# A change to a kernel

A Trainium2 kernel in Tile for eight cores. Each change is traced through the code before it is run; then its result is given, and at the end why.

## The inputs

From the reference program:

~~~python
D_MODEL = 2048
BATCH = 1
SEQ = 512
DEPTH = 1
HEAD_DIM = 128
N_FOX_HEADS = 8
N_NSA_HEADS = 8
N_NSA_KV_HEADS = 2
NSA_GROUP = N_NSA_HEADS // N_NSA_KV_HEADS
FOX_WIDTH = N_FOX_HEADS * HEAD_DIM
NSA_WIDTH = N_NSA_HEADS * HEAD_DIM
NSA_KV_WIDTH = N_NSA_KV_HEADS * HEAD_DIM
MIX_WIDTH = FOX_WIDTH + NSA_WIDTH
N_BRANCH = 3
CMP_BLOCK = 32
CMP_STRIDE = 16
SEL_BLOCK = 64
N_SEL = 8
WINDOW = 512
Q_BLOCK = 128
N_BUCKETS = 32
MAX_DISTANCE = 128
D_FF = -(-(8 * D_MODEL) // (3 * 256)) * 256
N_MOD = 6
IN_SPLITS = (FOX_WIDTH, FOX_WIDTH, FOX_WIDTH, N_FOX_HEADS, NSA_WIDTH,
             N_BRANCH * NSA_KV_WIDTH, N_BRANCH * NSA_KV_WIDTH, N_BRANCH * N_NSA_HEADS)
IN_WIDTH = 3 * FOX_WIDTH + N_FOX_HEADS + NSA_WIDTH + 2 * N_BRANCH * NSA_KV_WIDTH + N_BRANCH * N_NSA_HEADS
SCALE = HEAD_DIM ** -0.5
EPS = 1e-6
NEG = -1e30
FORCE = 1e6
kernel_name = 'hymba_fox_nsa_adaln_block'
_drawn_inputs = setup_float32
def setup_float32(seed: int = 0) -> dict:
    key = jax.random.key(0)
    ks = jax.random.split(key, 20)
    nrm = lambda k, shape, sc: jax.random.normal(k, shape, jnp.float32) * sc
    gain = lambda k, shape: 1.0 + 0.02 * jax.random.normal(k, shape, jnp.float32)
    return {
        'x': nrm(ks[0], (BATCH, SEQ, D_MODEL), 1.0),
        'c': nrm(ks[1], (BATCH, D_MODEL), 1.0),
        'ada_w': nrm(ks[2], (DEPTH, D_MODEL, N_MOD * D_MODEL), 0.02),
        'ada_b': nrm(ks[3], (DEPTH, N_MOD * D_MODEL), 0.02),
        'norm1_gain': gain(ks[4], (DEPTH, D_MODEL)),
        'norm2_gain': gain(ks[5], (DEPTH, D_MODEL)),
        'w_in': nrm(ks[6], (DEPTH, D_MODEL, IN_WIDTH), D_MODEL ** -0.5),
        'fox_f_bias': jax.random.uniform(ks[7], (DEPTH, N_FOX_HEADS), jnp.float32, 1.0, 4.0),
        'fox_q_gain': gain(ks[8], (DEPTH, HEAD_DIM)),
        'fox_k_gain': gain(ks[9], (DEPTH, HEAD_DIM)),
        'nsa_q_gain': gain(ks[10], (DEPTH, HEAD_DIM)),
        'nsa_k_gain': gain(ks[11], (DEPTH, N_BRANCH, HEAD_DIM)),
        'nsa_cmp_pos': nrm(ks[12], (DEPTH, 2, CMP_BLOCK, HEAD_DIM), 0.1),
        'nsa_cmp_w1': nrm(ks[13], (DEPTH, 2, CMP_BLOCK * HEAD_DIM, HEAD_DIM), (CMP_BLOCK * HEAD_DIM) ** -0.5),
        'nsa_cmp_w2': nrm(ks[14], (DEPTH, 2, HEAD_DIM, HEAD_DIM), HEAD_DIM ** -0.5),
        'rel_bias': nrm(ks[15], (N_BUCKETS, N_NSA_HEADS), 0.1),
        'mix_out_gain': gain(ks[16], (DEPTH, MIX_WIDTH)),
        'w_out': nrm(ks[17], (DEPTH, MIX_WIDTH, D_MODEL), MIX_WIDTH ** -0.5),
        'ffn_w_gate': nrm(ks[18], (DEPTH, D_MODEL, D_FF), D_MODEL ** -0.5),
        'ffn_w_up': nrm(jax.random.fold_in(ks[18], 1), (DEPTH, D_MODEL, D_FF), D_MODEL ** -0.5),
        'ffn_w_down': nrm(ks[19], (DEPTH, D_FF, D_MODEL), D_FF ** -0.5),
    }
def setup_float32(seed=0):
    import zlib
    import numpy as np
    out = dict(_drawn_inputs(seed))
    spreads = {}
    factors = {'norm1_gain': 7.249,
     'norm2_gain': 4.745,
     'fox_q_gain': 8.0,
     'fox_k_gain': 8.0,
     'nsa_q_gain': 8.0,
     'nsa_k_gain': 8.0,
     'rel_bias': 6.188,
     'mix_out_gain': 5.473}
    for name, (base, spread) in spreads.items():
        noise = np.random.default_rng([zlib.crc32(name.encode()), seed]).standard_normal(out[name].shape)
        drawn = base * np.exp(spread * noise) if base else spread * noise
        out[name] = jnp.asarray(drawn.astype(out[name].dtype))
    for name, factor in factors.items():
        out[name] = (out[name] * factor).astype(out[name].dtype)
    return out
def setup_inputs():
    return {k: jnp.asarray(v).astype(jnp.bfloat16) for k, v in setup_float32(0).items()}
~~~

## The kernel

This version passes the check below.

~~~python
import math
import ml_dtypes
import numpy as np
import concourse.bass as bass
from concourse import mybir
F32 = mybir.dt.float32
BF = mybir.dt.bfloat16
FH = mybir.dt.float16
ALU = mybir.AluOpType
ACT = mybir.ActivationFunctionType
AX = mybir.AxisListType
ET = mybir.EngineType
GROUPS = [list(range(8))]
D = 2048
S = 512
KT = 16
NT = 4
NCMP = 31
FFC = 704
EPS = 1e-6
NEG = -1e30
SCALE = 128 ** -0.5
CORES = ("core_a", "core_b", "hbm")
def input_shard_spec():
    return {
        "w_out": (None, None, CORES),
        "ffn_w_gate": (None, None, CORES),
        "ffn_w_up": (None, None, CORES),
        "ffn_w_down": (None, CORES, None),
    }
def _consts():
    eye = np.eye(128, dtype=np.float32)
    upper = np.triu(np.ones((128, 128), np.float32))
    a31 = np.zeros((128, 32), np.float32)
    a31[:NCMP, :NCMP] = np.eye(NCMP)[::-1]
    return np.concatenate([eye, eye[::-1], -eye, -upper, (1 - upper) * np.float32(NEG), a31], 1).astype(ml_dtypes.bfloat16)
def _bias_select():
    d = np.arange(-511, 513)
    n = np.maximum(d, 0)
    nf = np.maximum(n, 1).astype(np.float32)
    large = 16 + (np.log(nf / np.float32(16)) / math.log(8.0) * 16).astype(np.int32)
    b = np.where(n < 16, n, np.minimum(large, 31))
    t = np.zeros((33, 1024), np.float32)
    t[b, np.arange(1024)] += 1.0
    t[31, :] -= 1.0
    t[:, d < 0] = 0.0
    t[32, d < 0] = NEG
    return t
def kernel(tc, ins, outs):
    nc = tc.nc
    out = outs[0]
    with (
        tc.sbuf_pool(name="const", bufs=1) as cp,
        tc.sbuf_pool(name="wts", bufs=1) as wp,
        tc.sbuf_pool(name="work", bufs=2) as wk,
        tc.tile_pool(name="dram", bufs=1, space=bass.MemoryType.DRAM) as dp,
        tc.psum_pool(name="psum", bufs=8) as pp,
    ):
        with tc.manual_schedule(engines={ET.PE, ET.Activation, ET.DVE, ET.SP, ET.Pool}):
            _body(tc, nc, ins, out, cp, wp, wk, dp, pp)
SYNC = mybir.DependencyInfo(mybir.DependencyClass.Sync, mybir.DependencyReason.DATA)
def _body(tc, nc, ins, out, cp, wp, wk, dp, pp):
    V, A, G, T = nc.vector, nc.scalar, nc.gpsimd, nc.tensor
    pid = nc.partition_id()
    def ps(shape, dt=F32):
        return pp.tile(shape, dt, name="ps", tag="ps")
    queue = []
    win = [6.0]
    def load(tile, src, eng=None, us=0.4, after=None):
        ins_ = (eng or nc.sync).dma_start(out=tile, in_=src)
        if eng is None:
            if after is not None:
                tc.add_manual_dep(ins_.ins, after.ins.name, SYNC, reason="load order")
            total = 0.0
            for name, t in reversed(queue):
                if total > win[0]:
                    tc.add_manual_dep(ins_.ins, name, SYNC, reason="load throttle")
                    break
                total += t
            queue.append((ins_.ins.name, us))
        return ins_
    def allgather(dst, src, pattern, stream, rearrange=False):
        with tc.collective(replica_groups=GROUPS, shared_outs=[dst], sems=1, stream=stream) as cc:
            (recv,) = cc.sems
            kw = {"rearrange": pattern} if rearrange else {"repeat": pattern}
            inc = cc.remote_dma_broadcast_einops(dst, src, remote_sem=recv, **kw)
            cc.wait_inc(recv, inc, acquire=[dst])
    A.preload_act_table_set("natural_log_exp_and_others")
    cT = cp.tile([128, KT], BF, name="cT")
    load(cT[:], ins["c"][0].rearrange("(p k) -> p k", k=KT), nc.scalar)
    consts = cp.tile([128, 5 * 128 + 32], BF, name="consts")
    load(consts[:], nc.inline_tensor(_consts(), name="c_all")[:], nc.scalar)
    ident = consts[:, 0:128]
    anti = consts[:, 128:256]
    nident = consts[:, 256:384]
    maskT = consts[:, 512:640]
    anti31 = consts[0:NCMP, 640:640 + NCMP]
    adav = ins["ada_w"][0].rearrange("(p k) (v c) -> p k v c", k=KT, v=6)
    ada = {}
    def ada_load(v, a, b):
        if v not in ada:
            ada[v] = wp.tile([128, KT, 256], BF, name=f"ada{v}", tag="ada", bufs=3)
        load(ada[v][:, a:b], adav[:, a:b, v, bass.ds(pid * 256, 256)], us=0.2 * (b - a))
    xt = [wp.tile([128, D], BF, name=f"xt{i}", tag="x", bufs=4) for i in range(NT)]
    def x_load(i):
        load(xt[i][:], ins["x"][0, i * 128:(i + 1) * 128, :], us=1.6)
    prow = cp.tile([30, 128], BF, name="prow")
    adabv = ins["ada_b"][0].rearrange("(v c) -> v c", v=6)
    load(prow[0:12, :], adabv[:, bass.ds(pid * 256, 256)].rearrange("v (j p) -> v j p", p=128), nc.scalar)
    load(prow[12:28, :], ins["norm1_gain"][0].rearrange("(k p) -> k p", p=128), nc.scalar)
    load(prow[28:30, :], ins["norm2_gain"][0, bass.ds(pid * 256, 256)].rearrange("(j p) -> j p", p=128), nc.scalar)
    sel = wk.tile([33, 1024], BF, name="sel", tag="k4", bufs=4)
    load(sel[:], nc.inline_tensor(_bias_select().astype(ml_dtypes.bfloat16), name="c_sel")[:], G)
    rb = cp.tile([33, 1], BF, name="rb")
    V.memset(rb[:], 1.0)
    load(rb[0:32, :], ins["rel_bias"][:, bass.ds(pid, 1)], G)
    jd = (pid % 4) * 32
    posd = cp.tile([32, 2, 32], BF, name="posd")
    prog = cp.tile([8, 128], BF, name="prog")
    load(prog[0:1, :], ins["fox_q_gain"][:], G)
    load(prog[1:2, :], ins["fox_k_gain"][:], G)
    load(prog[2:3, :], ins["nsa_q_gain"][:], G)
    load(prog[3:6, :], ins["nsa_k_gain"][0], G)
    for n in range(2):
        load(prog[6 + n:7 + n, :], ins["mix_out_gain"][:, bass.ds(pid * 128 + n * 1024, 128)], G)
    fb = cp.tile([128, 1], BF, name="fb")
    load(fb[:], ins["fox_f_bias"][0, bass.ds(pid, 1)].partition_broadcast(128), G)
    for k in (0, 8):
        ada_load(1, k, k + 8)
        ada_load(0, k, k + 8)
    for i in range(NT):
        x_load(i)
    w_in = ins["w_in"][0]
    wi = wp.tile([128, KT, 708], BF, name="wi", tag="big", bufs=2)
    def wload(c0, base, width, step, after=None):
        for h in range(2 if width > 64 else 1):
            ks = slice(0, KT) if width <= 64 else slice(h * 8, h * 8 + 8)
            load(wi[:, ks, c0:c0 + width],
                 w_in[ks.start * 128:ks.stop * 128, bass.ds(pid * step + base, width)].rearrange("(k p) c -> p k c", p=128),
                 us=0.9 if width <= 64 else 1.45, after=after)
    wload(384, 4104 + 256, 32, 32)
    wload(416, 4104 + 512, 32, 32)
    onesm = cp.tile([128, 128], BF, name="onesm")
    V.memset(onesm[:], 1.0 / 128)
    onesN = cp.tile([128, 128], F32, name="onesN")
    V.memset(onesN[:], -1.0)
    epst = cp.tile([128, 1], F32, name="epst")
    V.memset(epst[:], EPS)
    def rsqrt(dst, src, scale):
        A.activation(dst, src, ACT.Ln, scale=scale, bias=epst[0:dst.shape[0], :])
        A.activation(dst, dst, ACT.Exp, scale=-0.5)
    def sigmoid_into(dst, src, shape):
        t = wk.tile(shape, F32, name="sg", tag=f"sg{shape[-1]}")
        V.tensor_scalar(t[:], src, -1.0, 80.0, ALU.mult, ALU.min)
        A.activation(t[:], t[:], ACT.Exp)
        V.tensor_scalar(t[:], t[:], 1.0, None, ALU.add)
        V.reciprocal(dst, t[:])
    csil = cp.tile([128, KT], FH, name="csil")
    csg = cp.tile([128, KT], F32, name="csg")
    sigmoid_into(csg[:], cT[:], [128, KT])
    V.tensor_tensor(csil[:], csg[:], cT[:], ALU.mult)
    identf = cp.tile([128, 128], F32, name="identf")
    V.tensor_copy(identf[:], ident)
    triN = cp.tile([128, 128], F32, name="triN")
    V.tensor_copy(triN[:], consts[:, 384:512])
    identh = cp.tile([128, 128], FH, name="identh")
    V.tensor_copy(identh[:], ident)
    def mod_part(p, vs, k0, k1):
        for n, v in enumerate(vs):
            for j in range(2):
                for k in range(k0, k1):
                    T.matmul(p[:, 2 * n + j:2 * n + j + 1], lhsT=ada[v][:, k, j * 128:(j + 1) * 128], rhs=csil[:, k:k + 1],
                             start=(k == 0 and n == 0 and j == 0), stop=(k == KT - 1 and n == len(vs) - 1 and j == 1),
                             skip_group_check=True)
    dgs = []
    rxs = []
    def norm_ssq(i):
        ssx = wk.tile([128, 2], F32, name="ssx", tag="ssx")
        junk = wk.tile([128, 1024], BF, name="junk", tag="k4", bufs=4)
        A.activation(junk[:], xt[i][:, 0:1024], ACT.Square, accum_out=ssx[:, 0:1])
        junk2 = wk.tile([128, 1024], BF, name="junk2", tag="k4", bufs=4)
        V.scalar_tensor_tensor(junk2[:], xt[i][:, 1024:], 1.0, xt[i][:, 1024:], ALU.mult, ALU.mult, accum_out=ssx[:, 1:2])
        rx = cp.tile([128, 1], F32, name=f"rx{i}")
        V.tensor_tensor(rx[:], ssx[:, 0:1], ssx[:, 1:2], ALU.add)
        rxs.append(rx)
    def norm_diag(i):
        rsqrt(rxs[i][:], rxs[i][:], 1.0 / D)
        dg = cp.tile([128, 128], FH, name=f"dg{i}")
        V.tensor_scalar(dg[:], ident, rxs[i][:], None, ALU.mult)
        dgs.append(dg)
    PRE = 5
    xps = {}
    def transpose_x(i, k):
        if k not in xps:
            xps[k] = ps([128, S])
        T.matmul(xps[k][:, i * 128:(i + 1) * 128], lhsT=xt[i][:, k * 128:(k + 1) * 128], rhs=dgs[i][:], start=True, stop=True)
    pm = ps([128, 4])
    mod_part(pm, (1, 0), 0, 8)
    pp_ = ps([128, 64], BF)
    T.transpose(pp_[:, 0:30], prow[:], ident[0:30, 0:30])
    pcol = cp.tile([128, 38], F32, name="pcol")
    V.tensor_copy(pcol[:, 0:30], pp_[:, 0:30])
    adab = pcol[:, 0:12].rearrange("p (v j) -> p v j", j=2)
    g1T = pcol[:, 12:28]
    g2T = pcol[:, 28:30]
    gqf = pcol[:, 30:36]
    mgT = pcol[:, 36:38]
    trow = cp.tile([1, 1024], BF, name="trow")
    mod_part(pm, (1, 0), 8, 16)
    modm = cp.tile([128, 2, 2], F32, name="modm")
    for n, v in enumerate((1, 0)):
        modi = V.tensor_tensor(modm[:, n], pm[:, 2 * n:2 * n + 2], adab[:, v, :], ALU.add)
    mods = cp.tile([128, 8, 4], F32, name="mods")
    allgather(mods[:], modm[:].rearrange("p a b -> p (a b)"), "R p f -> S p R f", "mods")
    for n in range(2):
        p = ps([1, 512])
        T.matmul(p[:], lhsT=rb[:], rhs=sel[:, n * 512:(n + 1) * 512], start=True, stop=True)
        A.activation(trow[:, n * 512:(n + 1) * 512], p[:], ACT.Copy)
    T.transpose(pp_[:, 30:38], prog[:], ident[0:8, 0:8])
    V.tensor_copy(pcol[:, 30:38], pp_[:, 30:38])
    V.tensor_scalar(gqf[:, 0:1], gqf[:, 0:1], SCALE, None, ALU.mult)
    V.tensor_scalar(gqf[:, 2:3], gqf[:, 2:3], SCALE, None, ALU.mult)
    norm_ssq(0)
    for i in range(NT):
        if i + 1 < NT:
            norm_ssq(i + 1)
        norm_diag(i)
        for k in range(PRE):
            transpose_x(i, k)
    win[0] = 3.4
    td = dp.tile([1, 1024], BF, name="td")
    tda = td[:]
    bT = cp.tile([128, 256], BF, name="bT")
    bcT = cp.tile([32, S], BF, name="bcT")
    load(td[:], trow[:], after=modi, us=0.1)
    wload(448, 4104, 32, 32)
    wload(480, 4872, 32, 32)
    load(posd[:], ins["nsa_cmp_pos"][0].rearrange("a l d -> d a l")[bass.ds(jd, 32)], us=0.9)
    w1 = cp.tile([128, 2, 8, 128], BF, name="w1")
    w1v = ins["nsa_cmp_w1"][0].rearrange("a (l q d) o -> a q d l o", q=4, d=128)
    for a in range(2):
        for q in range(4):
            load(w1[32 * q:32 * q + 32, a], w1v[a, q, bass.ds(jd, 32)])
    wload(0, 0, 128, 128)
    load(bT[:], bass.AP(tda.tensor, tda.offset + 384, [[1, 128], [1, 256]]), us=0.2)
    load(bcT[:], bass.AP(tda.tensor, tda.offset, [[16, 32], [1, S]]), us=0.1)
    wload(128, 1024, 128, 128)
    wload(512, 2048, 128, 128)
    wload(640, 4872 + 256, 32, 32)
    wload(672, 4872 + 512, 32, 32)
    wload(704, 3072, 1, 1)
    wload(705, 5640, 3, 3)
    w2 = cp.tile([128, 2, 128], BF, name="w2")
    load(w2[:], ins["nsa_cmp_w2"][0].rearrange("a d o -> d a o"))
    grp = (pid // 4) * 4
    kvd = dp.tile([8, 64, S], FH, name="kvd")
    kraw = cp.tile([128, 2, S], FH, name="kraw")
    def late_loads():
        for j in range(4):
            load(kraw[32 * j:32 * j + 32], kvd[bass.ds(grp + j, 1)].rearrange("r (b d) t -> d (r b) t", d=32), us=0.2)
        wload(256, 3080, 128, 128)
        tail_loads()
    modv = mods[:].rearrange("p r (v j) -> p v r j", v=2)
    s1 = cp.tile([128, 8, 2], F32, name="s1")
    sh1 = cp.tile([128, 8, 2], F32, name="sh1")
    V.scalar_tensor_tensor(s1[:], modv[:, 0], 1.0, g1T.rearrange("p (r j) -> p r j", j=2), ALU.add, ALU.mult)
    V.tensor_copy(sh1[:], modv[:, 1])
    s1f = s1[:].rearrange("p r j -> p (r j)")
    sh1f = sh1[:].rearrange("p r j -> p (r j)")
    hT = []
    pk = ps([128, S])
    for k in range(KT):
        if k % 4 == 0:
            hq = wp.tile([128, 4, S], FH, name=f"hT{k}", tag="h", bufs=4)
        h = hq[:, k % 4, :]
        if k % 2:
            A.activation(h, xps[k][:], ACT.Identity, scale=s1f[:, k:k + 1], bias=sh1f[:, k:k + 1])
        else:
            V.tensor_scalar(h, xps[k][:], s1f[:, k:k + 1], sh1f[:, k:k + 1], ALU.mult, ALU.add)
        hT.append(h)
        if k + PRE < KT:
            for i in range(NT):
                transpose_x(i, k + PRE)
        T.matmul(pk[:], lhsT=wi[:, k, 384:512], rhs=h, start=(k == 0), stop=(k == KT - 1))
    def projT(m):
        p = ps([128, S])
        for k in range(KT):
            T.matmul(p[:], lhsT=wi[:, k, m * 128:(m + 1) * 128], rhs=hT[k], start=(k == 0), stop=(k == KT - 1))
        return p
    kvm = cp.tile([64, S], FH, name="kvm")
    A.activation(kvm[:], pk[0:64, :], ACT.Copy)
    allgather(kvd[:], kvm[:], "R p c -> S R p c", "k")
    fl = cp.tile([128, 2, 8, 32], FH, name="fl")
    for q in range(4):
        V.tensor_copy(fl[32 * q:32 * q + 32, :, :, NCMP], posd[:].rearrange("d a (l q) -> d a l q", q=4)[:, :, :, q])
    for a in range(2):
        src = pk[64 + 32 * a:96 + 32 * a, :]
        for q in range(4):
            w = bass.AP(src.tensor, src.offset + q, [src.ap[0], [4, 8], [16, NCMP]])
            if q % 2:
                A.activation(fl[32 * q:32 * q + 32, a, :, 0:NCMP], w, ACT.Copy)
            else:
                V.tensor_copy(fl[32 * q:32 * q + 32, a, :, 0:NCMP], w)
    qkT = {}
    def rms_a(src, n):
        sq = wk.tile([128, n], BF, name="sq", tag=f"sq{n}")
        A.activation(sq[:], src, ACT.Square)
        return sq
    def rms_b(sq, src, g, n, dst):
        p = ps([128, n])
        T.matmul(p[:], lhsT=onesm[:], rhs=sq[:], start=True, stop=True)
        r = wk.tile([128, n], F32, name="rr", tag=f"rr{n}")
        rsqrt(r[:], p[:], 1.0)
        V.scalar_tensor_tensor(dst, src, gqf[:, g:g + 1], r[:], ALU.mult, ALU.mult)
    def rms_tile(nm):
        qkT[nm] = cp.tile([128, S], FH, name=nm)
        return qkT[nm][:]
    wo = wp.tile([128, KT, 256], BF, name="wo")
    xo = cp.tile([128, NT, 256], BF, name="xo")
    wgu = []
    wd = []
    def tail_loads():
        win[0] = 1.0
        def rows(t, nm, k0, k1, cols=None, per=4, us=1.0):
            v = ins[nm][0].rearrange("(k p) c -> p k c", p=128) if nm != "ffn_w_down" else ins[nm][0, 0:640].rearrange("(k p) c -> p k c", p=128)
            for k in range(k0, k1, per):
                load(t(k, k + per), v[:, k:k + per, cols] if cols else v[:, k:k + per], us=us)
        for v in (2,):
            for k in range(0, 16, 4):
                ada_load(v, k, k + 4)
        rows(lambda a, b: wo[:, a:b], "w_out", 0, 16, us=0.8)
        load(xo[:], ins["x"][0].rearrange("(i p) c -> p i c", p=128)[:, :, bass.ds(pid * 256, 256)], us=0.8)
        for v in (4, 3):
            for k in range(0, 16, 4):
                ada_load(v, k, k + 4)
        for c in range(2):
            wgu.append(wp.tile([128, KT, FFC], BF, name=f"wgu{c}", tag="big", bufs=2))
            for n, nm in enumerate(("ffn_w_gate", "ffn_w_up")):
                rows(lambda a, b: wgu[c][:, a:b, n * 352:n * 352 + 352], nm, 0, 16, slice(c * 352, c * 352 + 352), us=1.1)
            if c == 0:
                for k in range(0, 16, 4):
                    ada_load(5, k, k + 4)
        for q in range(3):
            t = wp.tile([128, 2, D], BF, name=f"wd{q}", tag="ada", bufs=3)
            if q < 2:
                rows(lambda a, b: t[:, a - 2 * q:b - 2 * q], "ffn_w_down", 2 * q, 2 * q + 2, per=1, us=1.6)
            else:
                load(t[:, 0], ins["ffn_w_down"][0, 512:640], us=1.6)
                load(t[0:64, 1], ins["ffn_w_down"][0, 640:704], us=0.8)
            wd.append(t)
    late_loads()
    cm = cp.tile([128, 64], F32, name="cm")
    cg = cp.tile([128, 8, 64], F32, name="cg")
    def compress_part():
        pw = ps([128, 2, 32])
        for a in range(2):
            for l in range(8):
                T.matmul(pw[:, a, :], lhsT=w1[:, a, l, :], rhs=fl[:, a, l, :], start=(l == 0), stop=(l == 7))
        V.tensor_copy(cm[:], pw[:].rearrange("p a c -> p (a c)"))
        allgather(cg[:], cm[:], "R p f -> S p R f", "c")
    vfox = cp.tile([128, NT, 129], BF, name="vfox")
    V.memset(vfox[:, :, 128:129], 1.0)
    vm = cp.tile([128, NT, 64], BF, name="vm")
    gts = cp.tile([128, NT, 4], F32, name="gts")
    def values(i):
        p = ps([128, 196])
        for k in range(KT):
            T.matmul(p[:], lhsT=hT[k][:, i * 128:(i + 1) * 128], rhs=wi[:, k, 512:708], start=(k == 0), stop=(k == KT - 1))
        V.tensor_copy(vm[:, i, :], p[:, 128:192])
        A.activation(vfox[:, i, 0:128], p[:, 0:128], ACT.Copy)
        V.tensor_copy(gts[:, i, :], p[:, 192:196])
    kcT = cp.tile([128, NCMP], FH, name="kcT")
    vc = cp.tile([NCMP, 129], BF, name="vc")
    V.memset(vc[:, 128:129], 1.0)
    ch = cp.tile([128, 2, 32], F32, name="ch")
    hc = cp.tile([128, 2, NCMP], F32, name="hc")
    hid = cp.tile([128, 2, NCMP], FH, name="hid")
    def compress_hidden():
        V.tensor_reduce(ch[:].rearrange("p a c -> p (a c)"), cg[:, bass.ds(grp, 4), :].rearrange("p r f -> p f r"), AX.X, ALU.add)
        V.tensor_tensor(hc[:], ch[:, :, 0:NCMP], ch[:, :, NCMP:32].to_broadcast([128, 2, NCMP]), ALU.add)
        sg = cp.tile([128, 2 * NCMP], F32, name="csg2")
        hf = hc[:].rearrange("p a c -> p (a c)")
        sigmoid_into(sg[:], hf, [128, 2 * NCMP])
        V.tensor_tensor(hid[:].rearrange("p a c -> p (a c)"), hf, sg[:], ALU.mult)
    def compress_out():
        p0 = ps([128, NCMP])
        T.matmul(p0[:], lhsT=w2[:, 0, :], rhs=hid[:, 0, :], start=True, stop=True)
        p1 = ps([NCMP, 128])
        T.matmul(p1[:], lhsT=hid[:, 1, :], rhs=w2[:, 1, :], start=True, stop=True)
        sq = rms_a(p0[:], NCMP)
        A.activation(vc[:, 0:128], p1[:], ACT.Copy)
        return p0, sq
    gate = cp.tile([128, NT, 3], F32, name="gate")
    fbf = cp.tile([128, 1], F32, name="fbf")
    V.tensor_copy(fbf[:], fb[:])
    lf = cp.tile([128, NT], F32, name="lf")
    lp = cp.tile([128, NT], F32, name="lp")
    V.memset(lp[:, 0:1], 0.0)
    nck = cp.tile([128, NT], F32, name="nck")
    nckb = cp.tile([128, S], F32, name="nckb")
    def decay():
        la = cp.tile([128, NT], F32, name="la")
        lz = cp.tile([128, NT], F32, name="lz")
        V.tensor_scalar(lz[:], gts[:, :, 0], fbf[:], None, ALU.add)
        V.tensor_scalar(lf[:], lz[:], 0.0, None, ALU.min)
        V.scalar_tensor_tensor(la[:], lf[:], 2.0, lz[:], ALU.mult, ALU.subtract)
        A.activation(la[:], la[:], ACT.Exp)
        A.activation(la[:], la[:], ACT.Ln, bias=1.0)
        V.tensor_tensor(lf[:], lf[:], la[:], ALU.subtract)
        for b in range(1, NT):
            V.tensor_tensor(lp[:, b:b + 1], lp[:, b - 1:b], lf[:, b - 1:b], ALU.add)
    def gates():
        gsrc = cp.tile([128, 12], F32, name="gsrc")
        V.tensor_copy(gsrc[:].rearrange("p (i g) -> p i g", g=3), gts[:, :, 1:4])
        sigmoid_into(gate[:].rearrange("p i g -> p (i g)"), gsrc[:], [128, 12])
    def decay_col():
        pc = ps([128, NT])
        T.matmul(pc[:], lhsT=triN[:], rhs=lf[:], start=True, stop=False)
        T.matmul(pc[:], lhsT=onesN[:], rhs=lp[:], start=False, stop=True)
        V.tensor_copy(nck[:], pc[:])
    def decay_row():
        pn = ps([128, S])
        for b in range(NT):
            T.matmul(pn[:, b * 128:(b + 1) * 128], lhsT=nck[:, b:b + 1].to_broadcast([128, 128]), rhs=identf[:], start=True, stop=True)
        V.tensor_copy(nckb[:], pn[:])
    vs = cp.tile([128, 2, NT, 129], BF, name="vs")
    V.memset(vs[:, :, :, 128:129], 1.0)
    vall = cp.tile([128, 8, NT * 64], BF, name="vall")
    vav = vall[:].rearrange("p r (i b d) -> p b r i d", i=NT, b=2)
    def group_values(b):
        V.tensor_copy(vs[:, b, :, 0:128].rearrange("p i (r d) -> p r i d", r=4), vav[:, b, bass.ds(grp, 4)])
    pfq = projT(0)
    sqq = rms_a(pfq[:], S)
    compress_part()
    pfk = projT(1)
    sqk = rms_a(pfk[:], S)
    rms_b(sqq, pfq[:], 0, S, rms_tile("fq"))
    values(0)
    rms_b(sqk, pfk[:], 1, S, rms_tile("fk"))
    values(1)
    sks = [rms_a(kraw[:, b, :], S) for b in range(2)]
    values(2)
    for nm, b, g in (("ks", 0, 4), ("kw", 1, 5)):
        rms_b(sks[b], kraw[:, b, :], g, S, rms_tile(nm))
    values(3)
    allgather(vall[:], vm[:].rearrange("p i f -> p (i f)"), "R p f -> S p R f", "v")
    decay()
    pnq = ps([128, S])
    def proj_nq(k0, k1):
        for k in range(k0, k1):
            T.matmul(pnq[:], lhsT=wi[:, k, 256:384], rhs=hT[k], start=(k == 0), stop=(k == KT - 1))
    proj_nq(0, 16)
    sqn = rms_a(pnq[:], S)
    decay_col()
    compress_hidden()
    decay_row()
    rms_b(sqn, pnq[:], 2, S, rms_tile("nq"))
    gates()
    p0, sqc = compress_out()
    gb = cp.tile([128, 2, 256], F32, name="gb")
    def gate_mod(n, v):
        p = ps([128, 2])
        mod_part(p, (v,), 0, KT)
        m = wk.tile([128, 2], F32, name="gm", tag="gm")
        V.tensor_tensor(m[:], p[:], adab[:, v, :], ALU.add)
        p2 = ps([128, 256])
        for j in range(2):
            T.matmul(p2[:, j * 128:(j + 1) * 128], lhsT=m[:, j:j + 1].to_broadcast([128, 128]), rhs=identf[:], start=True, stop=True)
        A.activation(gb[:, n, :], p2[:], ACT.Copy)
    m2 = cp.tile([128, 2, 2], F32, name="m2")
    s2 = cp.tile([128, 2], F32, name="s2")
    def norm2_mod():
        p = ps([128, 4])
        mod_part(p, (3, 4), 0, KT)
        V.tensor_tensor(m2[:].rearrange("p a b -> p (a b)"), p[:], pcol[:, 6:10], ALU.add)
        V.scalar_tensor_tensor(s2[:], m2[:, 1, :], 1.0, g2T, ALU.add, ALU.mult)
    pcT = cp.tile([NCMP, S], FH, name="pcT")
    st = {}
    def cmp_scores():
        psc = ps([128, NT, 32])
        for i in range(NT):
            qi = qkT["nq"][:, i * 128:(i + 1) * 128]
            T.matmul(psc[:, i, 0:NCMP], lhsT=qi, rhs=kcT[:], start=True, stop=False)
            T.matmul(psc[:, i, 0:NCMP], lhsT=bcT[0:NCMP, i * 128:(i + 1) * 128], rhs=anti31, start=False, stop=True)
        pst = ps([NCMP, S])
        T.matmul(pst[:], lhsT=kcT[:], rhs=qkT["nq"][:], start=True, stop=False)
        T.matmul(pst[:], lhsT=anti31, rhs=bcT[0:NCMP, :], start=False, stop=False)
        st["cmp"] = pst
        mc0 = cp.tile([128, NT], F32, name="mc0")
        V.tensor_reduce(mc0[:], psc[:, :, 0:NCMP], AX.X, ALU.max)
        mc = cp.tile([128, NT], BF, name="mc")
        V.tensor_scalar(mc[:], mc0[:], -1e20, None, ALU.max)
        st["mc"] = mc
    def cmp_probs():
        pst, mc = st.pop("cmp"), st.pop("mc")
        for i in range(NT):
            T.matmul(pst[:, i * 128:(i + 1) * 128], lhsT=mc[:, i:i + 1].to_broadcast([128, NCMP]), rhs=nident,
                     start=False, stop=(i == NT - 1))
        A.activation(pcT[:], pst[:], ACT.Exp)
    yall = [wp.tile([128, 8, 130], F32, name=f"yall{i}", tag="x", bufs=4) for i in range(NT)]
    UN = {"fox": ("fq", "fk"), "slc": ("nq", "ks"), "win": ("nq", "kw")}
    def unit_a(i, br):
        q, k = UN[br]
        n = (i + 1) * 128
        qi = qkT[q][:, i * 128:(i + 1) * 128]
        lo = max(0, i - 1) * 128
        p = ps([128, n])
        T.matmul(p[:], lhsT=qi, rhs=qkT[k][:, 0:n], start=True, stop=False)
        m = wk.tile([128, 1], BF, name="m", tag="m", bufs=6)
        if br == "fox":
            T.matmul(p[:, i * 128:n], lhsT=maskT, rhs=ident, start=False, stop=True)
            jk = wk.tile([128, S], F32, name="jk", tag="jk")
            V.tensor_tensor(jk[:, 0:n], p[:], nckb[:, 0:n], ALU.add)
            V.tensor_reduce(m[:], jk[:, 0:n], AX.X, ALU.max)
        else:
            if i:
                T.matmul(p[:, lo:lo + 128], lhsT=bT[:, 128:256], rhs=anti, start=False, stop=False)
            T.matmul(p[:, i * 128:n], lhsT=bT[:, 0:128], rhs=anti, start=False, stop=True)
            V.tensor_reduce(m[:], p[:], AX.X, ALU.max)
        pt = ps([128, i + 1, 128])
        for j in range(i + 1):
            T.matmul(pt[:, j, :], lhsT=qkT[k][:, j * 128:(j + 1) * 128], rhs=qi, start=(j == 0), stop=False, skip_group_check=True)
        if br == "fox":
            T.matmul(pt[:, i, :], lhsT=ident, rhs=maskT, start=False, stop=False, skip_group_check=True)
        else:
            if i:
                T.matmul(pt[:, i - 1, :], lhsT=anti, rhs=bT[:, 128:256], start=False, stop=False, skip_group_check=True)
            T.matmul(pt[:, i, :], lhsT=anti, rhs=bT[:, 0:128], start=False, stop=False, skip_group_check=True)
        st[i, br] = (m, pt)
    def unit_b(i, br):
        m, pt = st[i, br]
        T.matmul(pt[:], lhsT=m[:].to_broadcast([128, 128]), rhs=nident.unsqueeze(1).to_broadcast([128, i + 1, 128]),
                 start=False, stop=True, skip_group_check=True)
        e = wk.tile([128, NT, 128], FH, name="e", tag="e", bufs=4)
        if br == "fox":
            for j in range(i + 1):
                A.activation(e[:, j, :], pt[:, j, :], ACT.Exp, bias=nck[:, j:j + 1])
        else:
            A.activation(e[:, 0:i + 1, :], pt[:], ACT.Exp)
        st[i, br] = e
    def rcp(p, dst, g=None):
        V.reciprocal(dst, p[:, 128:129])
        if g is not None:
            V.tensor_tensor(dst, dst, g, ALU.mult)
    outs_ = {}
    def unit_c(i, br):
        if br == "fox":
            outs_[i] = (wk.tile([128, 4], F32, name="rs", tag="rs"), wk.tile([128, 130], F32, name="ysend", tag="ysend"),
                        wk.tile([128, 256], BF, name="y", tag="y"), wk.tile([128, 128], F32, name="o", tag="o"))
        rs, send, y, o = outs_[i]
        if br == "fox":
            e = st.pop((i, br))
            p = ps([128, 129])
            for j in range(i + 1):
                T.matmul(p[:], lhsT=e[:, j, :], rhs=vfox[:, j, :], start=(j == 0), stop=(j == i))
            V.reciprocal(rs[:, 0:1], p[:, 128:129])
            V.tensor_scalar(y[:, 0:128], p[:, 0:128], rs[:, 0:1], None, ALU.mult)
            jn = wk.tile([128, 128], BF, name="jn", tag="jn")
            A.activation(jn[:], y[:, 0:128], ACT.Square, accum_out=send[:, 128:129])
            return
        p = ps([128, 3, 129])
        T.matmul(p[:, 0, :], lhsT=pcT[:, i * 128:(i + 1) * 128], rhs=vc[:], start=True, stop=False, skip_group_check=True)
        for n, b in enumerate(("slc", "win")):
            e = st.pop((i, b))
            for j in range(i + 1):
                T.matmul(p[:, 1 + n, :], lhsT=e[:, j, :], rhs=vs[:, n, j, :], start=False, stop=(n == 1 and j == i), skip_group_check=True)
        V.tensor_scalar(rs[:, 1:4], p[:, :, 128], 1e-30, None, ALU.max)
        V.reciprocal(rs[:, 1:4], rs[:, 1:4])
        V.tensor_tensor(rs[:, 1:4], rs[:, 1:4], gate[:, i, :], ALU.mult)
        V.tensor_scalar(o[:], p[:, 0, 0:128], rs[:, 1:2], None, ALU.mult)
        V.scalar_tensor_tensor(o[:], p[:, 1, 0:128], rs[:, 2:3], o[:], ALU.mult, ALU.add)
        V.scalar_tensor_tensor(y[:, 128:256], p[:, 2, 0:128], rs[:, 3:4], o[:], ALU.mult, ALU.add)
        jn = wk.tile([128, 128], BF, name="jn", tag="jn")
        A.activation(jn[:], y[:, 128:256], ACT.Square, accum_out=send[:, 129:130])
    def attn_end(i):
        rs, send, y, o = outs_.pop(i)
        py = ps([128, 2, 128], BF)
        for n in range(2):
            T.transpose(py[:, n, :], y[:, n * 128:(n + 1) * 128], ident)
        V.tensor_tensor(send[:, 0:128].bitcast(BF).rearrange("p (n t) -> p n t", n=2), py[:],
                        mgT.unsqueeze(2).to_broadcast([128, 2, 128]), ALU.mult)
        allgather(yall[i][:], send[:], "R p f -> S p R f", "y")
    x1 = wp.tile([128, NT, 256], F32, name="x1")
    h2T = [wp.tile([128, 8, 256], FH, name=f"h2T{i}", tag="h", bufs=4) for i in range(NT)]
    ssas = {}
    def mix_a(i):
        ya = yall[i][:]
        rr = wk.tile([128, 2], F32, name="rr2", tag="rr2")
        V.tensor_reduce(rr[:], ya[:, :, 128:130].rearrange("p r s -> p s r"), AX.X, ALU.add)
        rsqrt(rr[:], rr[:], 1.0 / 1024)
        p = [ps([128, 256]), ps([128, 256])]
        for n in range(2):
            for r in range(8):
                T.matmul(p[n][:], lhsT=ya[:, r, n * 64:(n + 1) * 64].bitcast(BF), rhs=wo[:, n * 8 + r, :], start=(r == 0), stop=(r == 7))
        u = wk.tile([128, 256], F32, name="u", tag="u")
        A.activation(u[:], p[0][:], ACT.Copy, scale=rr[:, 0:1])
        V.scalar_tensor_tensor(u[:], p[1][:], rr[:, 1:2], u[:], ALU.mult, ALU.add)
        V.tensor_tensor(u[:], u[:], gb[:, 0, :], ALU.mult)
        V.tensor_tensor(x1[:, i, :], u[:], xo[:, i, :], ALU.add)
        jn = wk.tile([128, 256], BF, name="jn2", tag="jn2")
        ss = wk.tile([128, 1], F32, name="ss2", tag="ss2")
        A.activation(jn[:], x1[:, i, :], ACT.Square, accum_out=ss[:])
        ssa = wk.tile([128, 8], F32, name="ssa", tag="ssa")
        allgather(ssa[:], ss[:], "R p f -> S p (R f)", "s")
        xh = wk.tile([128, 256], BF, name="xh", tag="xh")
        V.tensor_copy(xh[:], x1[:, i, :])
        ssas[i] = ssa, xh
    def mix_b(i):
        ssa, xh = ssas.pop(i)
        r2 = wk.tile([128, 1], F32, name="r2", tag="r2")
        V.tensor_reduce(r2[:], ssa[:], AX.X, ALU.add)
        rsqrt(r2[:], r2[:], 1.0 / D)
        d2 = wk.tile([128, 128], FH, name="d2", tag="d2")
        V.tensor_scalar(d2[:], ident, r2[:], None, ALU.mult)
        pt = ps([128, 2, 128])
        for j in range(2):
            T.matmul(pt[:, j, :], lhsT=xh[:, j * 128:(j + 1) * 128], rhs=d2[:], start=True, stop=True)
        hs = wk.tile([128, 2, 128], FH, name="hs", tag="hs")
        V.tensor_scalar(hs[:, 0, :], pt[:, 0, :], s2[:, 0:1], m2[:, 0, 0:1], ALU.mult, ALU.add)
        A.activation(hs[:, 1, :], pt[:, 1, :], ACT.Identity, scale=s2[:, 1:2], bias=m2[:, 0, 1:2])
        allgather(h2T[i][:], hs[:].rearrange("p j t -> p (j t)"), "R p f -> S p R f", "h")
    acts = {}
    def ffn_g(i, c, *mid):
        if c == 0:
            acts[i] = wk.tile([128, FFC], BF, name="act", tag="act")
        act = acts[i]
        pg, pu = ps([128, 352]), ps([128, 352])
        for dst, base in ((pg, 0), (pu, 352)):
            for k in range(KT):
                T.matmul(dst[:], lhsT=h2T[i][:, k // 2, (k % 2) * 128:(k % 2) * 128 + 128],
                         rhs=wgu[c][:, k, base:base + 352], start=(k == 0), stop=(k == KT - 1))
            if base == 0:
                for fn, arg in mid:
                    fn(arg)
        sl = wk.tile([128, 352], F32, name="sl", tag="sl")
        A.activation(sl[:], pg[:], ACT.Exp, scale=-1.0)
        A.activation(sl[:], sl[:], ACT.Ln, bias=1.0)
        A.activation(sl[:], sl[:], ACT.Exp, scale=-1.0)
        V.tensor_tensor(sl[:], sl[:], pg[:], ALU.mult)
        V.tensor_tensor(act[:, c * 352:(c + 1) * 352], sl[:], pu[:], ALU.mult)
    prts = {}
    aTs = {}
    def ffn_t(i):
        act = acts.pop(i)
        pa = ps([128, 6, 128], BF)
        aT = wk.tile([128, 6, 128], BF, name="aT", tag="aT")
        for k in range(6):
            w = 128 if k < 5 else 64
            T.transpose(pa[0:w, k, :], act[:, k * 128:k * 128 + w], ident)
            if k == 2:
                V.tensor_copy(aT[:, 0:3, :], pa[:, 0:3, :])
        V.tensor_copy(aT[:, 3:5, :], pa[:, 3:5, :])
        V.tensor_copy(aT[0:64, 5, :], pa[0:64, 5, :])
        aTs[i] = aT
    def ffn_d(i, h=0, nh=1):
        aT = aTs[i]
        w8 = 256 // nh
        part = wk.tile([128, 8, w8], BF, name="part", tag="k4", bufs=4)
        q = 4 // nh
        for n in range(q):
            if nh == 1:
                cols = slice(n * 512, (n + 1) * 512)
                dst = part[:, 2 * n:2 * n + 2, :]
            else:
                cols = None
                dst = part[:, :, n * 64:(n + 1) * 64]
            p = ps([128, 512])
            for k in range(6):
                w = 128 if k < 5 else 64
                rhs = wd[k // 2][0:w, k % 2, :]
                if cols is not None:
                    rhs = rhs[:, cols]
                else:
                    c0 = h * w8 + n * 64
                    rhs = rhs.rearrange("p (r c) -> p r c", r=8)[:, :, c0:c0 + 64]
                T.matmul(p[:], lhsT=aT[0:w, k, :], rhs=rhs, start=(k == 0), stop=(k == 5))
            src = p[:].rearrange("p (r c) -> p r c", c=dst.shape[2])
            if n % 2:
                V.tensor_copy(dst, src)
            else:
                A.activation(dst, src, ACT.Copy)
        prt = wk.tile([128, 8, w8], BF, name="prt", tag="k4", bufs=4)
        allgather(prt[:], part[:].rearrange("p r c -> p (r c)"), "R p (S f) -> S p R f", "p", rearrange=True)
        prts[i, h] = prt
    def finish(i, h=0, nh=1):
        prt = prts.pop((i, h))
        w8 = 256 // nh
        p = ps([128, w8])
        for r in range(8):
            T.matmul(p[:], lhsT=ident, rhs=prt[:, r, :], start=(r == 0), stop=(r == 7))
        u = wk.tile([128, w8], F32, name="u2", tag="u2")
        V.tensor_tensor(u[:], p[:], gb[:, 1, h * w8:(h + 1) * w8], ALU.mult)
        res = wk.tile([128, w8], BF, name="res", tag="res")
        V.tensor_tensor(res[:], u[:], x1[:, i, h * w8:(h + 1) * w8], ALU.add)
        oall = wk.tile([128, 8, w8], BF, name="oall", tag="k4", bufs=4)
        allgather(oall[:], res[:], "R p f -> S p R f", "o")
        load(out[0, i * 128:(i + 1) * 128, :].rearrange("p (r c) -> p r c", r=8)[:, :, h * w8:(h + 1) * w8], oall[:])
    unit_a(0, "fox")
    rms_b(sqc, p0[:], 3, NCMP, kcT[:])
    unit_a(0, "slc")
    unit_a(0, "win")
    unit_b(0, "fox")
    cmp_scores()
    group_values(0)
    group_values(1)
    unit_b(0, "slc")
    unit_b(0, "win")
    cmp_probs()
    unit_c(0, "fox")
    unit_a(1, "fox")
    unit_c(0, "nsa")
    attn_end(0)
    unit_a(1, "slc")
    unit_a(1, "win")
    unit_b(1, "fox")
    gate_mod(0, 2)
    unit_b(1, "slc")
    unit_b(1, "win")
    unit_a(2, "fox")
    unit_c(1, "fox")
    mix_a(0)
    unit_c(1, "nsa")
    attn_end(1)
    norm2_mod()
    unit_a(2, "slc")
    unit_a(2, "win")
    unit_b(2, "fox")
    unit_b(2, "slc")
    unit_b(2, "win")
    unit_c(2, "fox")
    mix_b(0)
    unit_c(2, "nsa")
    attn_end(2)
    unit_a(3, "fox")
    unit_a(3, "slc")
    mix_a(1)
    unit_b(3, "fox")
    unit_a(3, "win")
    unit_b(3, "slc")
    unit_b(3, "win")
    unit_c(3, "fox")
    unit_c(3, "nsa")
    attn_end(3)
    ffn_g(0, 0, (mix_b, 1))
    mix_a(2)
    ffn_g(0, 1)
    mix_b(2)
    ffn_g(1, 0, (mix_a, 3))
    ffn_g(1, 1, (mix_b, 3))
    gate_mod(1, 5)
    ffn_t(0)
    ffn_g(2, 0)
    ffn_d(0)
    ffn_t(1)
    ffn_g(2, 1)
    ffn_d(1)
    ffn_g(3, 0)
    finish(0)
    ffn_t(2)
    ffn_g(3, 1)
    finish(1)
    ffn_d(2)
    ffn_t(3)
    ffn_d(3, 0, 2)
    finish(2)
    ffn_d(3, 1, 2)
    finish(3, 0, 2)
    finish(3, 1, 2)
~~~

## The check

Each version is built for the chip and then run in the instruction-level simulator with its race detector on. The run must end, and the outputs must be finite and agree with the reference within bounds. A version can fail by a data race, a semaphore race, a deadlock, NaN or inf, wrong values, a read of memory that it has not written, or a refusal by the build. The simulator fills memory that was never written with NaN and refuses most reads of bytes that still belong to an earlier tile. Tile gives a tile its slot at its first write; tiles of one tag take their slots in the order in which the code first writes them, while other ready work may be reordered; a deadlock over slots is found when the kernel is built.

## Change 1, to the kernel above

~~~diff
--- before.py
+++ after.py
@@ -244,21 +244,25 @@
     wload(0, 0, 128, 128)
     load(bT[:], bass.AP(tda.tensor, tda.offset + 384, [[1, 128], [1, 256]]), us=0.2)
     load(bcT[:], bass.AP(tda.tensor, tda.offset, [[16, 32], [1, S]]), us=0.1)
-    wload(128, 1024, 128, 128)
-    wload(512, 2048, 128, 128)
-    wload(640, 4872 + 256, 32, 32)
-    wload(672, 4872 + 512, 32, 32)
-    wload(704, 3072, 1, 1)
-    wload(705, 5640, 3, 3)
-    w2 = cp.tile([128, 2, 128], BF, name="w2")
-    load(w2[:], ins["nsa_cmp_w2"][0].rearrange("a d o -> d a o"))
+    wload(256, 3080, 128, 128)
     grp = (pid // 4) * 4
     kvd = dp.tile([8, 64, S], FH, name="kvd")
     kraw = cp.tile([128, 2, S], FH, name="kraw")
-    def late_loads():
+    w2 = cp.tile([128, 2, 128], BF, name="w2")
+    load(w2[:], ins["nsa_cmp_w2"][0].rearrange("a d o -> d a o"))
+    def v_loads():
+        for h in range(2):
+            load(wi[:, h * 8:h * 8 + 8, 512:640],
+                 w_in[h * 1024:(h + 1) * 1024, bass.ds(pid * 128 + 2048, 128)].rearrange("(k p) c -> p k c", p=128), us=1.45)
+        wload(640, 4872 + 256, 32, 32)
+        wload(672, 4872 + 512, 32, 32)
         for j in range(4):
             load(kraw[32 * j:32 * j + 32], kvd[bass.ds(grp + j, 1)].rearrange("r (b d) t -> d (r b) t", d=32), us=0.2)
-        wload(256, 3080, 128, 128)
+        wload(704, 3072, 1, 1)
+        wload(705, 5640, 3, 3)
+    def late_loads():
+        v_loads()
+        wload(128, 1024, 128, 128)
         tail_loads()
     modv = mods[:].rearrange("p r (v j) -> p v r j", v=2)
     s1 = cp.tile([128, 8, 2], F32, name="s1")
@@ -345,6 +349,7 @@
             if q < 2:
                 rows(lambda a, b: t[:, a - 2 * q:b - 2 * q], "ffn_w_down", 2 * q, 2 * q + 2, per=1, us=1.6)
             else:
+                V.memset(t[64:128, 1], 0.0)
                 load(t[:, 0], ins["ffn_w_down"][0, 512:640], us=1.6)
                 load(t[0:64, 1], ins["ffn_w_down"][0, 640:704], us=0.8)
             wd.append(t)
@@ -429,34 +434,6 @@
     vav = vall[:].rearrange("p r (i b d) -> p b r i d", i=NT, b=2)
     def group_values(b):
         V.tensor_copy(vs[:, b, :, 0:128].rearrange("p i (r d) -> p r i d", r=4), vav[:, b, bass.ds(grp, 4)])
-    pfq = projT(0)
-    sqq = rms_a(pfq[:], S)
-    compress_part()
-    pfk = projT(1)
-    sqk = rms_a(pfk[:], S)
-    rms_b(sqq, pfq[:], 0, S, rms_tile("fq"))
-    values(0)
-    rms_b(sqk, pfk[:], 1, S, rms_tile("fk"))
-    values(1)
-    sks = [rms_a(kraw[:, b, :], S) for b in range(2)]
-    values(2)
-    for nm, b, g in (("ks", 0, 4), ("kw", 1, 5)):
-        rms_b(sks[b], kraw[:, b, :], g, S, rms_tile(nm))
-    values(3)
-    allgather(vall[:], vm[:].rearrange("p i f -> p (i f)"), "R p f -> S p R f", "v")
-    decay()
-    pnq = ps([128, S])
-    def proj_nq(k0, k1):
-        for k in range(k0, k1):
-            T.matmul(pnq[:], lhsT=wi[:, k, 256:384], rhs=hT[k], start=(k == 0), stop=(k == KT - 1))
-    proj_nq(0, 16)
-    sqn = rms_a(pnq[:], S)
-    decay_col()
-    compress_hidden()
-    decay_row()
-    rms_b(sqn, pnq[:], 2, S, rms_tile("nq"))
-    gates()
-    p0, sqc = compress_out()
     gb = cp.tile([128, 2, 256], F32, name="gb")
     def gate_mod(n, v):
         p = ps([128, 2])
@@ -544,7 +521,7 @@
             V.tensor_tensor(dst, dst, g, ALU.mult)
     outs_ = {}
     def unit_c(i, br):
-        if br == "fox":
+        if i not in outs_:
             outs_[i] = (wk.tile([128, 4], F32, name="rs", tag="rs"), wk.tile([128, 130], F32, name="ysend", tag="ysend"),
                         wk.tile([128, 256], BF, name="y", tag="y"), wk.tile([128, 128], F32, name="o", tag="o"))
         rs, send, y, o = outs_[i]
@@ -605,13 +582,16 @@
         xh = wk.tile([128, 256], BF, name="xh", tag="xh")
         V.tensor_copy(xh[:], x1[:, i, :])
         ssas[i] = ssa, xh
-    def mix_b(i):
+    def mix_b1(i):
         ssa, xh = ssas.pop(i)
         r2 = wk.tile([128, 1], F32, name="r2", tag="r2")
         V.tensor_reduce(r2[:], ssa[:], AX.X, ALU.add)
         rsqrt(r2[:], r2[:], 1.0 / D)
         d2 = wk.tile([128, 128], FH, name="d2", tag="d2")
         V.tensor_scalar(d2[:], ident, r2[:], None, ALU.mult)
+        ssas[i] = d2, xh
+    def mix_b2(i):
+        d2, xh = ssas.pop(i)
         pt = ps([128, 2, 128])
         for j in range(2):
             T.matmul(pt[:, j, :], lhsT=xh[:, j * 128:(j + 1) * 128], rhs=d2[:], start=True, stop=True)
@@ -620,24 +600,28 @@
         A.activation(hs[:, 1, :], pt[:, 1, :], ACT.Identity, scale=s2[:, 1:2], bias=m2[:, 0, 1:2])
         allgather(h2T[i][:], hs[:].rearrange("p j t -> p (j t)"), "R p f -> S p R f", "h")
     acts = {}
-    def ffn_g(i, c, *mid):
-        if c == 0:
-            acts[i] = wk.tile([128, FFC], BF, name="act", tag="act")
-        act = acts[i]
-        pg, pu = ps([128, 352]), ps([128, 352])
-        for dst, base in ((pg, 0), (pu, 352)):
-            for k in range(KT):
-                T.matmul(dst[:], lhsT=h2T[i][:, k // 2, (k % 2) * 128:(k % 2) * 128 + 128],
-                         rhs=wgu[c][:, k, base:base + 352], start=(k == 0), stop=(k == KT - 1))
-            if base == 0:
-                for fn, arg in mid:
-                    fn(arg)
+    def ffn_half(i, c, base):
+        p = ps([128, 352])
+        for k in range(KT):
+            T.matmul(p[:], lhsT=h2T[i][:, k // 2, (k % 2) * 128:(k % 2) * 128 + 128],
+                     rhs=wgu[c][:, k, base:base + 352], start=(k == 0), stop=(k == KT - 1))
+        return p
+    sls = {}
+    def gate_p(i, c):
+        pg = ffn_half(i, c, 0)
         sl = wk.tile([128, 352], F32, name="sl", tag="sl")
         A.activation(sl[:], pg[:], ACT.Exp, scale=-1.0)
         A.activation(sl[:], sl[:], ACT.Ln, bias=1.0)
         A.activation(sl[:], sl[:], ACT.Exp, scale=-1.0)
+        sls[i, c] = sl, pg
+    def up_p(i, c):
+        if c == 0:
+            acts[i] = wk.tile([128, 768], BF, name="act", tag="act")
+            V.memset(acts[i][:, FFC:], 0.0)
+        sl, pg = sls.pop((i, c))
         V.tensor_tensor(sl[:], sl[:], pg[:], ALU.mult)
-        V.tensor_tensor(act[:, c * 352:(c + 1) * 352], sl[:], pu[:], ALU.mult)
+        pu = ffn_half(i, c, 352)
+        V.tensor_tensor(acts[i][:, c * 352:(c + 1) * 352], sl[:], pu[:], ALU.mult)
     prts = {}
     aTs = {}
     def ffn_t(i):
@@ -645,12 +629,10 @@
         pa = ps([128, 6, 128], BF)
         aT = wk.tile([128, 6, 128], BF, name="aT", tag="aT")
         for k in range(6):
-            w = 128 if k < 5 else 64
-            T.transpose(pa[0:w, k, :], act[:, k * 128:k * 128 + w], ident)
+            T.transpose(pa[:, k, :], act[:, k * 128:k * 128 + 128], ident)
             if k == 2:
                 V.tensor_copy(aT[:, 0:3, :], pa[:, 0:3, :])
-        V.tensor_copy(aT[:, 3:5, :], pa[:, 3:5, :])
-        V.tensor_copy(aT[0:64, 5, :], pa[0:64, 5, :])
+        A.activation(aT[:, 3:6, :], pa[:, 3:6, :], ACT.Copy)
         aTs[i] = aT
     def ffn_d(i, h=0, nh=1):
         aT = aTs[i]
@@ -666,14 +648,13 @@
                 dst = part[:, :, n * 64:(n + 1) * 64]
             p = ps([128, 512])
             for k in range(6):
-                w = 128 if k < 5 else 64
-                rhs = wd[k // 2][0:w, k % 2, :]
+                rhs = wd[k // 2][:, k % 2, :]
                 if cols is not None:
                     rhs = rhs[:, cols]
                 else:
                     c0 = h * w8 + n * 64
                     rhs = rhs.rearrange("p (r c) -> p r c", r=8)[:, :, c0:c0 + 64]
-                T.matmul(p[:], lhsT=aT[0:w, k, :], rhs=rhs, start=(k == 0), stop=(k == 5))
+                T.matmul(p[:], lhsT=aT[:, k, :], rhs=rhs, start=(k == 0), stop=(k == 5))
             src = p[:].rearrange("p (r c) -> p r c", c=dst.shape[2])
             if n % 2:
                 V.tensor_copy(dst, src)
@@ -695,74 +676,114 @@
         oall = wk.tile([128, 8, w8], BF, name="oall", tag="k4", bufs=4)
         allgather(oall[:], res[:], "R p f -> S p R f", "o")
         load(out[0, i * 128:(i + 1) * 128, :].rearrange("p (r c) -> p r c", r=8)[:, :, h * w8:(h + 1) * w8], oall[:])
-    unit_a(0, "fox")
-    rms_b(sqc, p0[:], 3, NCMP, kcT[:])
+    pfq = projT(0)
+    sqq = rms_a(pfq[:], S)
+    compress_part()
+    pnq = projT(2)
+    sqn = rms_a(pnq[:], S)
+    rms_b(sqq, pfq[:], 0, S, rms_tile("fq"))
+    values(0)
+    rms_b(sqn, pnq[:], 2, S, rms_tile("nq"))
+    sks = [rms_a(kraw[:, 0, :], S)]
+    values(1)
+    rms_b(sks[0], kraw[:, 0, :], 4, S, rms_tile("ks"))
+    sks.append(rms_a(kraw[:, 1, :], S))
+    values(2)
+    rms_b(sks[1], kraw[:, 1, :], 5, S, rms_tile("kw"))
+    values(3)
+    allgather(vall[:], vm[:].rearrange("p i f -> p (i f)"), "R p f -> S p R f", "v")
+    pfk = projT(1)
+    compress_hidden()
+    decay()
+    sqk = rms_a(pfk[:], S)
     unit_a(0, "slc")
     unit_a(0, "win")
-    unit_b(0, "fox")
-    cmp_scores()
+    p0, sqc = compress_out()
+    rms_b(sqk, pfk[:], 1, S, rms_tile("fk"))
+    decay_col()
+    unit_b(0, "slc")
+    unit_b(0, "win")
+    rms_b(sqc, p0[:], 3, NCMP, kcT[:])
+    gates()
+    decay_row()
     group_values(0)
     group_values(1)
-    unit_b(0, "slc")
-    unit_b(0, "win")
+    unit_a(0, "fox")
+    cmp_scores()
+    unit_a(1, "slc")
+    unit_b(0, "fox")
     cmp_probs()
     unit_c(0, "fox")
+    unit_a(1, "win")
+    unit_c(0, "nsa")
+    unit_b(1, "slc")
     unit_a(1, "fox")
-    unit_c(0, "nsa")
     attn_end(0)
-    unit_a(1, "slc")
-    unit_a(1, "win")
+    unit_b(1, "win")
     unit_b(1, "fox")
     gate_mod(0, 2)
-    unit_b(1, "slc")
-    unit_b(1, "win")
-    unit_a(2, "fox")
+    unit_a(2, "slc")
+    unit_c(1, "nsa")
+    mix_a(0)
     unit_c(1, "fox")
-    mix_a(0)
-    unit_c(1, "nsa")
     attn_end(1)
     norm2_mod()
-    unit_a(2, "slc")
     unit_a(2, "win")
+    unit_b(2, "slc")
+    unit_a(2, "fox")
+    unit_b(2, "win")
+    mix_b1(0)
     unit_b(2, "fox")
-    unit_b(2, "slc")
-    unit_b(2, "win")
+    unit_c(2, "nsa")
+    mix_b2(0)
     unit_c(2, "fox")
-    mix_b(0)
-    unit_c(2, "nsa")
+    mix_a(1)
     attn_end(2)
-    unit_a(3, "fox")
     unit_a(3, "slc")
-    mix_a(1)
-    unit_b(3, "fox")
     unit_a(3, "win")
+    gate_p(0, 0)
     unit_b(3, "slc")
     unit_b(3, "win")
+    unit_a(3, "fox")
+    mix_b1(1)
+    up_p(0, 0)
+    unit_c(3, "nsa")
+    unit_b(3, "fox")
+    mix_b2(1)
+    mix_a(2)
+    gate_p(0, 1)
     unit_c(3, "fox")
-    unit_c(3, "nsa")
+    up_p(0, 1)
     attn_end(3)
-    ffn_g(0, 0, (mix_b, 1))
-    mix_a(2)
-    ffn_g(0, 1)
-    mix_b(2)
-    ffn_g(1, 0, (mix_a, 3))
-    ffn_g(1, 1, (mix_b, 3))
+    gate_p(1, 0)
+    mix_b1(2)
+    up_p(1, 0)
+    mix_b2(2)
+    mix_a(3)
+    gate_p(1, 1)
     gate_mod(1, 5)
+    up_p(1, 1)
     ffn_t(0)
-    ffn_g(2, 0)
+    gate_p(2, 0)
+    mix_b1(3)
     ffn_d(0)
+    mix_b2(3)
+    up_p(2, 0)
     ffn_t(1)
-    ffn_g(2, 1)
+    gate_p(2, 1)
     ffn_d(1)
-    ffn_g(3, 0)
+    up_p(2, 1)
     finish(0)
+    gate_p(3, 0)
     ffn_t(2)
-    ffn_g(3, 1)
+    up_p(3, 0)
     finish(1)
+    gate_p(3, 1)
+    up_p(3, 1)
     ffn_d(2)
     ffn_t(3)
+    finish(2)
     ffn_d(3, 0, 2)
-    finish(2)
     ffn_d(3, 1, 2)
     finish(3, 0, 2)
     finish(3, 1, 2)
~~~

### Trace

1. The hunks in order.
 - Load hunk: `wload(256, 3080, ...)` moves early. The loads of columns 512:640, 640, 672, 704 and 705 move into `v_loads()`, and `wload(128, 1024, ...)` comes after it. The `kraw` loads sit between the `wload`s. Touches `wi`, `w2`, `kraw` and the SP order.
 - Tail hunk: `V.memset(t[64:128, 1], 0.0)` on `wd2`, pool tag "ada", bufs=3.
 - The projection block is removed and reissued at the end with `projT(2)` for `pnq`.
 - `unit_c`: `if i not in outs_`.
 - `mix_b` splits into `mix_b1` and `mix_b2`, passing `d2, xh` through `ssas`.
 - `ffn_g` splits into `gate_p` and `up_p`; `act` grows to 768 columns with a zeroed tail.
 - `ffn_t` and `ffn_d` use all 128 partitions for k=5.
 - The closing call sequence is reordered.

2. Load hunk: is each column range of `wi` written before it is read?
 - Columns 384:512 are unchanged.
 - `projT(0)` reads 0:128, loaded by `wload(0, 0, ...)`.
 - `projT(2)` reads 256:384, loaded by the early `wload(256, ...)`.
 - `values` reads 512:708: 512:640 by the explicit halves, 640:672, 672:704, 704, and 705:708.
 - `projT(1)` reads 128:256, loaded last in `late_loads`.
 The whole width is covered and `late_loads()` precedes the readers in the text. `kraw` reads `kvd` after the "k" `allgather`, which is also earlier in the text. This holds.

3. Tail hunk: which slot does the memset need, and when is it free? First writes under tag "ada", in code order:
 - `ada1` slot 0, `ada0` slot 1, `ada2` slot 2 (first line of `tail_loads`);
 - `ada4` slot 0 after `ada1`, `ada3` slot 1 after `ada0`;
 - `ada5` slot 2 after `ada2`, whose reader is `gate_mod(0, 2)`;
 - `wd0` and `wd1` after `ada3` and `ada4`, whose reader is `norm2_mod()`;
 - `wd2` after `ada5`, whose only reader is `gate_mod(1, 5)`.
 Slots are named by age; whichever frees first, three tiles fit, so `wd2`, the ninth, needs the sixth, `ada5`, or an earlier-freed slot. Of the eight before it, `wd0`, `wd1` and `ada5` hold all three slots. `wd0` and `wd1` are read by `ffn_d`, later still. So `wd2` waits for the matmuls of `gate_mod(1, 5)`.

4. Which engine now makes that first write? Before the change it was `load(t[:, 0], ...)` on `nc.sync`. The SP queue carries these loads and the output stores, so a long stall there costs compute nothing that the loads behind it do not feed. Now the first write is `V.memset(t[64:128, 1], 0.0)`, on VectorE. `tail_loads()` runs inside `late_loads()`, called just after the `fl` copies. The body is under `tc.manual_schedule(engines={ET.PE, ET.Activation, ET.DVE, ET.SP, ET.Pool})`, and DVE is in that set, so its instructions plausibly keep the written order. The Trainium skill (PSUM page, engine against sequencer instructions) states that the VectorE queue is strict FIFO, so a waiting instruction holds those behind it.

5. What stands behind the memset on VectorE?
 - `V.memset(vfox...)` and the memsets of `vc`, `lp`, `vs`.
 - `V.tensor_copy(cm[:], ...)` in `compress_part`, which feeds the "c" gather.
 - `V.scalar_tensor_tensor(dst, src, ...)` in each `rms_b`, which writes `fq`, `nq`, `ks`, `kw`, `fk`, `kcT`.
 - The `V.tensor_reduce(m[:], ...)` in each `unit_a`.
 Does `gate_mod(1, 5)` need any of them? It is a PE block placed after `gate_p(1, 1)`. PE is also in the manual set, and ahead of it stand `unit_a(0, "slc")`, whose matmul reads `qkT["nq"]`, and `gate_p(0, 0)`, which reads `h2T[0]`. Both depend on VectorE instructions behind the memset.

6. The cycle in full: the memset waits for the release of `ada5`; that waits for the PE matmuls of `gate_mod(1, 5)`; in PE order those wait for `unit_a(0, "slc")`; that waits for `rms_b(sqn, ...)` on VectorE; that stands behind the memset. Even `ada5`'s own load needs `ada2` released by `gate_mod(0, 2)`, which also comes after `unit_a(0, ...)` on PE. Could timing avoid it? No slot of the three can come free earlier, by step 3. Only the scheduler letting VectorE work pass the memset would break the cycle. The code of `manual_schedule` is not printed, but its engine set names DVE, so that escape looks unlikely.

7. The memset's operand: partitions 64 to 127, plane 1, bf16 in SBUF, which is legal. The load of `t[0:64, 1]` covers the other half, so the whole plane is defined for `rhs = wd[k // 2][:, k % 2, :]`. Values are not at fault.

8. `ffn_t`: `act` is [128, 768]; k=5 reads 640:768. Columns 640:704 come from `up_p(i, 1)` and 704:768 from `V.memset(acts[i][:, FFC:], 0.0)`. `pa[:, 5, :]` is then fully written before `A.activation(aT[:, 3:6, :], ...)`. The zero rows of `aT` meet the zero rows of `wd2`. Clean.

9. `gate_p` and `up_p`: does `sls` hold a stale pair? Calls run `gate_p(0, 0)`, `up_p(0, 0)`, ... `gate_p(3, 1)`, `up_p(3, 1)`, so one pair is open at a time and `pg` keeps one PSUM slot. `act` has two slots; `acts[2]` is first written in `up_p(2, 0)`, after `ffn_t(0)` has read `acts[0]`. Fine.

10. `mix_b1(i)` pops `(ssa, xh)` and stores `(d2, xh)`; `mix_b2(i)` pops that. The order for i=0, 1, 2, 3 is `mix_a`, `mix_b1`, `mix_b2`. `norm2_mod()` writes `s2`, `m2` before `mix_b2(0)`, and `gate_mod(0, 2)` writes `gb[:, 0]` before `mix_a(0)`. These are in order.

11. `unit_c`: for i=1 "nsa" comes first and allocates; "fox" then finds the entry, and `attn_end` pops it. `e` has four slots; at i=1, slc, win and fox are open together, three. PSUM at `unit_a(0, "win")`: `pfk`, two `pt` and one `p` are live, then `p0`, `p1` and an `rms_b` tile, under eight. No new wait arises here.

12. Weighing. The reordered sequence, the padded FFN and the moved loads all trace cleanly. The one fault is the early VectorE memset of `wd2`, whose slot is freed only by PE work that depends on VectorE instructions behind it. On in-order queues it is certain and would be met when slots are assigned in the build. The forecast is a deadlock; the remaining doubt is whether the scheduler lets later VectorE work overtake the memset.

Verdict before the run: it deadlocks (chance of passing: 8 in 100).

### Result

The version deadlocked.

~~~text
concourse.bass_interp.DeadlockException: Deadlock detected!
Tile ada5_521 (needed by I-522, InstDMACopy from kernel.py::70) is waiting for a slot of tag 'ada' of pool 'wts' (bufs=3); all of that tag's slots are held by ada2_492, ada3_507, ada4_502.
If the tiles on a line above must be live at the same time, raise bufs= for their tag or give some of them another tag.
Core 0, ins I-523, InstDMACopy from kernel.py::70 deadlocked waiting for instruction I-522, InstDMACopy from kernel.py::70 to start in instruction I-523
Core 0, ins I-524, InstDMACopy from kernel.py::70 deadlocked waiting for instruction I-523, InstDMACopy from kernel.py::70 to start in instruction I-524
Core 0, ins I-529, InstDMACopy from kernel.py::70 deadlocked waiting for instruction I-528, InstDMACopy from kernels/tile_own_657f4b1e
~~~

## Trying a fix

Step 6 found it. Its `ada5` remark is the message's tile line: I-522 waits while `ada2_492`, `ada3_507` and `ada4_502` hold all three slots. I-523 and I-524 queue behind it; the message is cut at I-529. The memset must leave the early VectorE position and precede `ffn_d(0)`.

~~~diff
--- before.py
+++ after.py
@@ -350,5 +350,4 @@
                 rows(lambda a, b: t[:, a - 2 * q:b - 2 * q], "ffn_w_down", 2 * q, 2 * q + 2, per=1, us=1.6)
             else:
-                V.memset(t[64:128, 1], 0.0)
                 load(t[:, 0], ins["ffn_w_down"][0, 512:640], us=1.6)
                 load(t[0:64, 1], ins["ffn_w_down"][0, 640:704], us=0.8)
@@ -767,4 +766,5 @@
     gate_p(2, 0)
     mix_b1(3)
+    V.memset(wd[2][64:128, 1], 0.0)
     ffn_d(0)
     mix_b2(3)
~~~

The SP load becomes the first write of `wd2` again, so VectorE can run the work that leads to `gate_mod(0, 2)` and `gate_mod(1, 5)`. The moved memset stands after both and before the first `ffn_d`, so every padded row is written before it is read. The memset and the loads touch disjoint bytes. The remaining risk is a second fault hidden by the early stop, in the reordered attention and gathers; the recounted slots leave room. Chance of passing: 85 in 100.

The patched version passed the check.

The run confirms that moving the memset's line cures the fault for the check; the patched version was not run on a chip. The padded rows are still zeroed before `ffn_d(0)` reads them, so the change keeps its full-partition matmuls and gives up only the early place of the memset. Directly after `gate_mod(1, 5)` would also do by the code, but no run tried it.

## Why change 1 failed

The deciding rule comes from the slot rule under "The check" and the engine set in the code: a slot comes with the first write, and with `ET.DVE` in `tc.manual_schedule` later VectorE work does not pass a waiting instruction. The scheduler's code for the second half is not printed; the deadlock and the repair bear it out. Before the change, SP made the first write and the matmuls read only `[0:w]`, so no memset was needed.

On a chip. The build stops while the instructions are being ordered, so no program exists and nothing reaches a chip.

The trace in hindsight. Step 6 decided it, with step 3 supplying the slot order and step 4 the change of first writer from SP to VectorE; these hold in what decides the case.

Steps 7 and 8 on the padded rows are upheld by the patched version, which keeps them. It passed, so the check found no second fault.

To carry over. When an instruction on an engine that keeps the written order becomes the first write of a tile whose pool tag rotates, count which earlier tile's release it waits for, and check that neither the writes nor the readers of that earlier tile need, directly or through other engines, anything standing behind the instruction on its engine.
